# A change to a kernel

A Trainium2 kernel in raw Bass. Each change is traced through the code before it is run; then its result is given, and at the end why.

## The inputs

From the reference program:

~~~python
D_MODEL = 1024
BATCH = 1
SEQ = 1024
DEPTH = 1
GDN_HEADS = 4
GDN_HEAD_DIM = 128
GDN_WIDTH = GDN_HEADS * GDN_HEAD_DIM
GDN_CONV = 4
GDN_CHUNK = 64
DIL_HEADS = 8
DIL_HEAD_DIM = 64
DIL_WIDTH = DIL_HEADS * DIL_HEAD_DIM
DIL_PATTERNS = ((128, 1), (512, 4), (2048, 16))
BAND_BLOCK = 128
MIX_WIDTH = GDN_WIDTH + DIL_WIDTH
IN_COLS = 3 * GDN_WIDTH + GDN_WIDTH + 2 * GDN_HEADS + 3 * DIL_WIDTH
D_FF = 2816
FFN_CONV = 3
EPS = 1e-6
D_MIX = D_MODEL
D_A = D_MIX // 2
D_B = D_MIX - D_A
CHUNK = 128
H_A = 4
HD_A = D_A // H_A
H_B = 4
HD_B = D_B // H_B
CONV_W = 31
D_FF_2 = 4 * D_MODEL
IN_COLS_2 = 2 * D_A + 2 * D_B
_drawn_inputs = setup_inputs
def setup_inputs(seed=0):
    out = dict(first_inputs(seed))
    for name, value in second_inputs(seed + 1).items():
        if name != "x":
            out[name + "_2"] = value
    return out
def setup_inputs(seed=0):
    import zlib
    import numpy as np
    out = dict(_drawn_inputs(seed))
    spreads = {}
    factors = {'norm1_w': 3.159,
     'gdn_norm_w': 5.619,
     'norm2_w': 3.696,
     'sgu_ln_g_2': 4.012,
     'sgu_ln_b_2': 8.0,
     'conv_b_2': 3.793,
     'conv_ln_g_2': 2.751,
     'conv_ln_b_2': 7.267}
    for name, (base, spread) in spreads.items():
        noise = np.random.default_rng([zlib.crc32(name.encode()), seed]).standard_normal(out[name].shape)
        drawn = base * np.exp(spread * noise) if base else spread * noise
        out[name] = __import__('jax').numpy.asarray(drawn.astype(out[name].dtype))
    for name, factor in factors.items():
        out[name] = (out[name] * factor).astype(out[name].dtype)
    return out
~~~

## The kernel

This version passes the check below. Parts that the changes do not touch are left out, as marked.

~~~python
from contextlib import ExitStack
import numpy as np
import concourse.bass as bass
from concourse import mybir
F32 = mybir.dt.float32
F32R = mybir.dt.float32r
ACT = mybir.ActivationFunctionType
ALU = mybir.AluOpType
AX_X = mybir.AxisListType.X
P = 128
D = 1024
S = 1024
KT = D // P
TT = S // P
HALF = 512
EPS = 1e-6
# ... lines 17 to 24 left out
U_QKVB, U_QKV, U_Z, U_OUT1 = 0, 12, 24, 28
# ... lines 26 to 28 left out
C_N1, C_N2, C_NF, C_M1, C_M2, C_MF, C_CONV, C_CB, C_LG, C_LB = 0, 8, 16, 24, 32, 40, 48, 96, 100, 104
C_GN, C_FF01, C_FF2, C_C31 = 108, 128, 256, 384
C_SG, C_SB = 109, 113
T_EQ, T_IK, T_BP, T_G, T_NGC, T_NGAM, T_GE, T_KE, T_N = 0, 4, 8, 12, 16, 20, 24, 28, 32
# ... lines 33 to 60 left out
        self.tile, self.bank, self.act = {}, {}, {}
        self.singles, self.groups, self.shared = [], [], []
        self.at, self.matmul_us, self.vector_us = U_OUT1, 0.0, 0.0
# ... lines 64 to 85 left out
    def prep(self, k):
        if k < U_DENSE:
            self.put("high" if k in self.kept else "prep", k)
# ... lines 89 to 125 left out
    def down(self, f, a, p, stats=None):
# ... lines 127 to 146 left out
    def square(self, r, k):
        return ([("acc", r, k - 2)] if k >= 3 else []) + [("sq", r, k)]
# ... lines 149 to 264 left out
class Mixers:
    TILES = (4, 7, 0, 3), (5, 6, 1, 2)
# ... lines 267 to 380 left out
    def place(self):
        engine = {name: e for e, names in self.ON.items() for name in names}
        after = {stage: [] for stage in self.needs}
# ... lines 384 to 395 left out
        turn = {name: 0 for name in families}
# ... lines 397 to 399 left out
        self.at = {}
# ... lines 401 to 432 left out
def program(nc, a, out):
    ctx = ExitStack()
    with ctx:
# ... lines 436 to 439 left out
        def sb(name, shape, dt=F32, where=ctx):
            return where.enter_context(nc.sbuf_tensor(name, shape, dt))
        def sem(name):
            return ctx.enter_context(nc.semaphore(name))
        PS = ctx.enter_context(nc.psum_tensor("PS", [P, 8, HALF], F32))
        def acc(s):
            return PS[:, 2 * s:2 * s + 2, :].rearrange("p a b -> p (a b)")
# ... lines 447 to 450 left out
        par = sb("par", [P, 512])
        ident = sb("ident", [P, P])
        triu = sb("triu", [P, P])
        ones = sb("ones", [P, P])
        small = sb("small", [P, 256])
        bahl, baw = sb("bahl", [P, 8, 16], F32R), sb("baw", [P, 8, 8])
        bah, bal = bahl[:, :, 0:8], bahl[:, :, 8:16]
        tab = sb("tab", [P, TT, T_N])
        raw = sb("raw", [P, 2, D])
        wh, wl = sb("wh", [P, 4, D], F32R), sb("wl", [P, 4, D], F32R)
        hh, hl = sb("hh", [P, KT, S], F32R), sb("hl", [P, KT, S], F32R)
# ... lines 462 to 478 left out
        with ExitStack() as z:
            xin = sb("xin", [P, TT, D], where=z)
            pack = sb("pack", [P, 4, P], where=z)
        with ExitStack() as z:
            st = sb("st", [P, 4, S], where=z)
            cacc = sb("cacc", [P, 2, S], where=z)
            sqb = sb("sqb", [P, S], where=z)
            tmpt = cacc[:, 0, 0:HALF].rearrange("p (a b) -> p a b", b=64)
        with ExitStack() as z:
# ... lines 488 to 494 stand in the diff
            tail = sb("tail", [P, 2 * FF1, 2], where=z)
            gc, uc = sb("gc", [P, HALF], where=z), sb("uc", [P, HALF], where=z)
            nacc, sq = sb("nacc", [P, HALF], where=z), sb("sq", [P, HALF], where=z)
# ... lines 498 to 501 left out
            sgwt, bias = sb("sgwt", [P, GH, P], where=z), sb("bias", [P, GH, P], where=z)
            sgb, cs = sb("sgb", [P, HALF], where=z), sb("cs", [P, HALF], where=z)
        def whs(slot):
# ... lines 505 to 512 stand in the diff
            return 1 if r in (N_B, F_B, F_B + 1, N_B2, O_B) else 0
        def sums(r):
            return vg[:, 0] if r in (N_A, N_A2) else nacc[:]
# ... lines 516 to 539 left out
        def out_tile(t):
            return (vg if t < 2 else vt)[:, 2 * (t % 2):2 * (t % 2) + 2, :].rearrange("p a n -> p (a n)")
        def sent_before(k):
# ... lines 543 to 550 stand in the diff
            o_sq o_v o_sd o_r on_ready ot_mm og_ready oh_ready ol_ready
            vt_mm vb_ready s_mm s_max s_neg s_exp rd_ready s_even p_mm p_evac pv_mm b_hi b_lo
            x_done u_evac f_one f_two f_silu a_f a_hi a_lo r_relu d_mm q_sq q_acc q_cols q_v q_sd q_diag q_spread q_R
# ... lines 554 to 557 left out
        w_loaded = [sem(f"w_loaded{i}") for i in range(2)]
# ... lines 559 to 562 left out
        tile_moved = [sem(f"tile_moved{i}") for i in range(4)]
# ... lines 564 to 566 left out
        w_in, w_out, w_up, w_down = a["w_in"][0], a["w_out"][0], a["w_up"][0], a["w_down"][0]
        w_in2, w_out2, w_ff1, w_ff2 = a["w_in_2"][0], a["w_out_2"][0], a["w_ff1_2"][0], a["w_ff2_2"][0]
        def cols(w, c):
            return w.rearrange("(k p) n -> p k n", p=P)[:, :, bass.ds(c, P)]
# ... lines 571 to 584 left out
        def _(sp):
            def load(k, src, m=0, i=0, down=False):
                if k >= 2:
# ... lines 588 to 600 stand in the diff
            sp.dma_start(pack[C_CONV:C_CONV + 48, 0],
                         a["conv_qkv_w"][0].rearrange("a (r p) -> (a r) p", p=P)).then_inc(s["pack_loaded"], 16)
            for name, lo in (("conv_b_2", C_CB), ("conv_ln_g_2", C_LG), ("conv_ln_b_2", C_LB),
                             ("sgu_ln_g_2", C_SG), ("sgu_ln_b_2", C_SB)):
                sp.dma_start(pack[lo:lo + 4, 0], a[name][0].rearrange("(r p) -> r p", p=P)).then_inc(s["pack_loaded"], 16)
            sp.dma_start(pack[C_GN:C_GN + 1, 0], a["gdn_norm_w"]).then_inc(s["pack_loaded"], 16)
            ff = a["ffn_conv_w"][0].rearrange("a (r p) -> (a r) p", p=P)
# ... lines 608 to 617 stand in the diff
                    load(U_QKV + u, cols(w_in, (4 * i + u) * P), 4, i)
            def chunk(c):
                if c >= 2:
                    sp.wait_ge(s["og_ready"], c - 1)
                sp.dma_start(ch[:, c % 2], qkvz_s[:, :, c * P:(c + 1) * P]).then_inc(ch_loaded[c % 2], 16)
            def pair(i):
                if i >= 2:
                    sp.wait_ge(s["s_mm"], 12 * (i - 1))
                sp.dma_start(qkvb[i % 2][:], qkvb_s.rearrange("p (m t) s -> p m t s", m=3)[:, :, i, :]).then_inc(pair_loaded[i % 2], 16)
            for n in range(2):
                load(U_Z + n, cols(w_in, 1536 + P * n))
            sp.wait_ge(s["x_spilled"], 16)
# ... lines 630 to 663 left out
            def load(k, src, down=False):
                if k - 2 in kept:
                    sp.wait_ge(s["w_hi"], k - 1)
                else:
                    sp.wait_ge(s["w_lo"], dense.split_before(k - 1))
                dst = raw[:, k % 2] if down else raw[:, k % 2].rearrange("p (k n) -> p k n", k=KT)
                sp.dma_start(dst, src).then_inc(w_loaded[k % 2], 16)
                back(k - 1)
# ... lines 672 to 677 left out
            for stage in dense.order:
# ... lines 679 to 696 left out
                elif stage[0] == "group" and stage[4] == 0:
                    k, p = unit_of[("down",) + stage[1:4]], stage[3]
                    for m in range(2):
                        load(k + m, rows(w_down if stage[1] == 1 else w_ff2, (2 * p + m) * P), down=True)
            back(U_DENSE - 1)
            for b in range(4):
# ... lines 703 to 717 stand in the diff
            for i in range(3):
                for u in range(4):
                    pool.wait_ge(s["st_written"], 13 + u + 4 * i)
                    pool.dma_start(qkvz_s[:, bass.ds(4 * i + u, 1), :], st[:, u:u + 1]).then_inc(st_free[u], 16)
            nc.gpsimd.memset(G["TTf"][:], 0.0).then_inc(s["consts_set"], 1)
            nc.gpsimd.memset(G["St"][:], 0.0).then_inc(s["s_ready"], 1)
            for n in range(4):
                pool.wait_ge(s["st_written"], U_Z + n + 1)
                pool.dma_start(qkvz_s[:, 12 + n], st[:, n]).then_inc(st_free[n], 16)
            for b in range(4):
                pool.wait_ge(st_free[b], 16 * 7)
            pool.wait_ge(s["x_spilled"], 16)
# ... lines 730 to 732 left out
            for stage in dense.order:
# ... lines 734 to 744 left out
                elif stage[0] == "fturn":
                    a_, t = stage[1:]
                    pool.wait_ge(s["fin_evac"], count("fin_evac", *stage))
                    at = a_ * HALF + t * P
                    pool.dma_start(out[0, at:at + P, :], out_tile(t)).then_inc(out_moved[t], 16)
        @block.scalar
        def _(act):
            A = nc.scalar.activation
            def prep(k, slot, m=0, i=0):
                act.wait_ge(w_loaded[k % 2], 16 * (k // 2 + 1) + 8 * m * i)
# ... lines 755 to 797 stand in the diff
                      scale=par[:, bass.ds(C_CONV + 36 + 4 * i + u, 1)]).then_inc(s["tap0"], 1)
                    act.wait_ge(s["conv"], 12 * i + 3 * u + 3)
                    act.wait_ge(st_free[u], 48 + 16 * i)
                    if i < 2:
                        A(st[:, u], cacc[:, u % 2], ACT.Silu).then_inc(s["silu"], 1)
                        act.wait_ge(s["silu"], 4 * i + u + 1)
                        if i or u:
                            act.wait_ge(s["col_mm"], 4 * i + u)
# ... lines 806 to 819 stand in the diff
                    A(tmpt[:, 1], tmpt[:, 0], ACT.Sqrt).then_inc(s["tab_act"], 1)
                    act.wait_ge(s["tab_dve"], 2)
# ... lines 822 to 830 stand in the diff
                if name == "gam":
                    act.wait_ge(s["d_ready"], c + 1)
                    if c:
                        act.wait_ge(s["qd_ready"], c)
                    A(G["gam"][:], heads(1), ACT.Exp).then_inc(s["gam_ready"], 1)
                elif name == "E":
                    act.wait_ge(s["d_ready"], c + 1)
                    A(G["E"][:], G["E"][:], ACT.Exp).then_inc(s["e_ready"], 1)
# ... lines 839 to 885 left out
                elif name == "exp":
# ... lines 887 to 889 left out
                    A(soft(j)[:, e, 0:n], soft(j)[:, e, 0:n], ACT.Exp, bias=ac[:, 1, 2 * j + e:2 * j + e + 1],
                      accum_out=ac[:, 2, 2 * j + e:2 * j + e + 1]).then_inc(s["s_exp"], 1)
# ... lines 892 to 897 left out
                elif name == "pt":
                    j, m, e = stage[2:]
                    lo, hi, _ = mixers.keys(c, j, m)
# ... lines 901 to 905 left out
                elif name == "bhi":
                    j = stage[2]
                    at = mixers.TILES[p][j] * P
# ... lines 909 to 911 left out
            def evacuate(stage, dst, col, free, done_before):
                name, a_, j = stage
                J = j if name == "gate" else FF1 + j
                bank = PS[:, bank_of[stage][0], :]
# ... lines 916 to 930 left out
            for stage in dense.order:
# ... lines 932 to 1006 left out
                elif name == "dev":
# ... lines 1008 to 1013 left out
                    A(cs[:], vt[:, t], ACT.Square, bias=small[:, 40 + t:41 + t],
                      accum_out=small[:, 48 + t:49 + t]).then_inc(s["v_ssq"], 1)
# ... lines 1016 to 1057 left out
                elif name == "fcols":
                    act.wait_ge(s["q_v"], count("q_v", *stage))
                    A(small[:, 136:140], small[:, 128:132], ACT.Sqrt).then_inc(s["q_sd"], 1)
        @block.vector
        def _(dve):
            V_ = nc.vector
            TTo, STT, TS = V_.tensor_tensor, V_.scalar_tensor_tensor, V_.tensor_scalar
            chain = [0]
            def done(ins):
                chain[0] += 1
                ins.then_inc(s["v_chain"], 1)
                dve.wait_ge(s["v_chain"], chain[0])
# ... lines 1070 to 1135 stand in the diff
                            dve.wait_ge(s["conv"], 12 * i + 3 * u + d - 1)
# ... lines 1137 to 1143 stand in the diff
            dve.wait_ge(s["rows_loaded"], 32)
            TS(tmpt[:, 0].rearrange("p (t c) -> p t c", c=8), PS[:, 7, 0:96].rearrange("p (t c) -> p t c", c=12)[:, :, 1:9],
               EPS, None, ALU.add).then_inc(s["tab_dve"], 1)
# ... lines 1147 to 1152 left out
            STT(tmpt[:, 4, 32:64], tmpt[:, 4, 0:32], -1.0, tmpt[:, 4, 0:32], ALU.mult, ALU.max).then_inc(s["tab_dve"], 1)
            dve.wait_ge(s["tab_act"], 4)
# ... lines 1155 to 1169 left out
            done(TS(w, tmpt[:, 4, 0:32], 0.0, None, ALU.max))
            done(STT(pl, pl, 2.0, w, ALU.mult, ALU.add))
            done(STT(tab[:, :, T_G:T_G + 4], pl.rearrange("p (t c) -> p t c", c=4), -1.0,
# ... lines 1173 to 1180 stand in the diff
            done(V_.tensor_copy(ge, PS[:, 5, 32:64].rearrange("p (t c) -> p t c", c=4)))
            TTo(ke, ge, ngc, ALU.add).then_inc(s["tab_dve"], 1)
            dve.wait_ge(s["tab_act"], 7)
# ... lines 1184 to 1189 stand in the diff
                    last = STT(out[:, h], in0[:, h], tab[:, c, col + h:col + h + 1], in1(h), op0, op1)
                return last
            for stage in mixers.order["dve"]:
                name, c = stage[:2]
                p, i = c % 2, c // 2
                if name == "D":
# ... lines 1196 to 1198 left out
                    by_head(G["E"], heads(1), T_NGC, c, lambda h: neg[:], ALU.add, ALU.add).then_inc(s["d_ready"], 1)
# ... lines 1200 to 1278 left out
                elif name == "ttr":
                    j, m, e = stage[2:]
                    lo, hi, n = mixers.keys(c, j, m)
# ... lines 1282 to 1305 left out
                elif name == "blo":
                    j = stage[2]
                    at = mixers.TILES[p][j] * P
# ... lines 1309 to 1317 left out
            for stage in dense.order:
                name, a_ = stage[0], (stage[1] if len(stage) > 1 else None)
                bank = bank_of[stage][0] if stage in bank_of else None
# ... lines 1321 to 1344 left out
                elif name == "two":
                    J = stage[2]
                    dst = gc if J < FF1 else uc
# ... lines 1348 to 1371 left out
                elif name == "ax":
# ... lines 1373 to 1376 left out
                    col = (C_N2 if r in (N_A, N_B) else C_M1 if r in (F_A + 1, F_B + 1) else C_M2) + k
# ... lines 1378 to 1467 left out
                elif name == "fturn":
# ... lines 1469 to 1473 left out
                    two = PS[:, final_bank(a_, t):final_bank(a_, t) + 2, :].rearrange("p a n -> p (a n)")
                    STT(out_tile(t), two, small[:, 144 + t:145 + t], cg[:].rearrange("p a n -> p (a n)")[:, 0:D],
                        ALU.mult, ALU.mult).then_inc(s["fin_evac"], 1)
# ... lines 1477 to 1490 stand in the diff
                            last = mm(acc(bank)[:, t * HALF:(t + 1) * HALF], w(slot)[:, cut],
                                      h[:, kk, t * HALF:(t + 1) * HALF], start=kk == order[0] and n == 0,
                                      stop=kk == order[-1] and n == 2)
                last.then_inc(s["w_used"], 1)
            def down(k, slot, b, count, xw, m=0, i=0):
                pe.wait_ge(s["w_lo"], k + 1 + m * i)
                pe.wait_ge(s["a_lo"], count)
                for t in range(KT):
                    pe.wait_ge(s["x_written"], xw + t - 1)
                    cut = slice(t * P, t * P + P)
                    for n, (w, h) in enumerate(((whs, fh), (whs, fl), (wls, fh))):
                        for q in range(2):
                            last = mm(acc(2 + t % 2)[:, q * HALF:(q + 1) * HALF], w(slot)[:, cut],
                                      h[:, b, q * HALF:(q + 1) * HALF], start=n == 0, stop=n == 2)
                    last.then_inc(s["d_mm" if t < KT - 1 else "w_used"], 1)
            def columns(src, dst, stop):
# ... lines 1507 to 1522 stand in the diff
                    free(t)
                    for kk in range(KT):
                        cut = slice(kk * P, kk * P + P)
                        for n, (w, h) in enumerate(((wh, hh), (wl, hh), (wh, hl))):
# ... lines 1527 to 1553 stand in the diff
                    unit(U_QKV + u, u, u % 2, 4, i)
                    if 0 < 4 * i + u <= 8:
                        pe.wait_ge(s["st_written"], 12 + 4 * i + u)
# ... lines 1557 to 1559 left out
                        last.then_inc(s["col_mm"], 1)
# ... lines 1561 to 1566 left out
            last.then_inc(s["ba_mm"], 1)
            for n in range(4):
                pe.wait_ge(s["st_written"], U_Z + n - 1)
                unit(U_Z + n, n, n % 2)
                if n == 0:
                    pe.wait_ge(s["ba_copied"], 1)
                    for t in range(TT):
# ... lines 1574 to 1579 stand in the diff
            def four(bank, left, right):
                for h in range(GH):
                    last = mm(heads(bank)[:, h], left[:, h], right[:, h], start=True, stop=True)
# ... lines 1583 to 1595 left out
            for stage in mixers.order["pe"]:
                name, c = stage[:2]
                p, i = c % 2, c // 2
                q_, k_, v_ = ch[:, p, 0:4], ch[:, p, 4:8], ch[:, p, 8:12]
                if name == "gc":
# ... lines 1601 to 1607 stand in the diff
                elif name == "kk":
                    pe.wait_ge(s["gam_ready"], c + 1)
# ... lines 1610 to 1637 left out
                elif name == "join":
                    pe.wait_ge(s["lev_u"], 7 * c + 7)
                    for h in range(GH):
                        last = mm(corner[0:64, h], G["U"][64:128, h], G["TTT"][64:128, 1, h], start=True, stop=True)
                    last.then_inc(s["lev_w"], 1)
                elif name == "qk":
# ... lines 1644 to 1650 stand in the diff
                    pe.wait_ge(s["at_ready"], c + 1)
                    turn_tiles(2, k_).then_inc(s["kT_mm"], 1)
# ... lines 1653 to 1679 left out
                    turn_tiles(2, G["on"]).then_inc(s["ot_mm"], 1)
                elif name == "vt":
                    pe.wait_ge(pair_loaded[i % 2], 16 * (i // 2 + 1))
# ... lines 1683 to 1689 stand in the diff
                elif name == "sc":
                    j, m = stage[2:]
                    lo, hi, _ = mixers.keys(c, j, m)
                    at, k = mixers.TILES[p][j] * P, step(c, j, m)
# ... lines 1694 to 1697 left out
                    for e in range(2):
                        rows_ = slice(64 * e, 64 * e + 64)
# ... lines 1700 to 1702 left out
                elif name == "tr":
                    j, m = stage[2:]
                    lo, hi, _ = mixers.keys(c, j, m)
# ... lines 1706 to 1713 left out
                elif name == "pv":
                    j, m = stage[2:]
                    lo, hi, n = mixers.keys(c, j, m)
# ... lines 1717 to 1746 left out
            def half_unit(stage, a_):
                k, bank = unit_of[stage], PS[:, bank_of[stage][0], :]
# ... lines 1749 to 1758 left out
            def down_group(stage):
                fn, a_, p, t = stage[1:]
                k, bank = unit_of["down", fn, a_, p], PS[:, bank_of[stage][0], :]
# ... lines 1762 to 1844 left out
    at = np.arange(P)
    row, col = at[:, None] % 64, at[None, :64]
# ... lines 1847 to 1864 left out
~~~

## The check

Each version is built for the chip and then run in the instruction-level simulator with its race detector on. The run must end, and the outputs must be finite and agree with the reference within bounds. A version can fail by a data race, a semaphore race, a deadlock, NaN or inf, wrong values, a read of memory that it has not written, or a refusal by the build. The simulator fills memory that was never written with NaN and refuses most reads of bytes that still belong to an earlier tile.

## Change 1, to the kernel above

~~~diff
--- before.py
+++ after.py
@@ -488,7 +488,7 @@
             sb("before_sqt", [P, 11, S], where=z)
             sqt = sb("sqt", [P, 2, S], where=z)
             diag = sb("diag", [P, TT, P], where=z)
-            hf = sb("hf", [P, 2, S], where=z)
+            Rb = sb("Rb", [P, S], where=z)
         with ExitStack() as z:
             fh, fl = sb("fh", [P, 3, HALF], F32R, where=z), sb("fl", [P, 3, HALF], F32R, where=z)
             ubuf = sb("ubuf", [P, HALF + 2], where=z)
@@ -505,8 +505,6 @@
             return wh[:, slot]
         def wls(slot):
             return wl[:, slot]
-        def normed(k):
-            return (hf if k // 2 % 2 == 0 else sqt)[:, k % 2]
         def span(a):
             return slice(a * HALF, a * HALF + HALF)
         def half_of(r):
@@ -543,8 +541,8 @@
             return sum(1 for m in sent if m < k and m % 4 == k % 4)
         def final_bank(a, t):
             return 6 if a == 0 else (6, 0, 2, 4)[t]
-        names = """const_loaded rows_loaded pack_loaded par_mm par_ready consts_set xt_mm x_written x_spilled w_hi w_lo
-            w_used n_sq n_v n_sd n_diag n_R n_x n_hi n_lo n_lo_odd v_chain tap0 conv silu
+        names = """const_loaded rows_loaded pack_loaded triu_loaded n1_loaded par_mm par_ready consts_set xt_mm x_written x_spilled w_hi w_lo
+            w_used n_sq n_v n_sd n_diag n_R n_hi n_lo scaled x_one r_copied v_chain tap0 conv silu
             col_mm ba_loaded ba_hi ba_lo ba_mm ba_copied st_written phase_end tab_dve tab_act tab_mm tables_loaded
             gc_mm d_ready gam_ready e_ready kk_mm lt_ready i_ready lev_l lev_u lev_w lev_t tf_ready tx_ready
             z_loaded qk_mm at_ready kT_mm ke_ready vT_mm v_ready qd_ready ks_mm r_ready u_mm u_ready o_mm su_mm s_ready
@@ -588,13 +586,9 @@
                     sp.wait_ge(s["w_lo"], k - 1 + m * i)
                 dst = raw[:, k % 2] if down else raw[:, k % 2].rearrange("p (k n) -> p k n", k=KT)
                 sp.dma_start(dst, src).then_inc(w_loaded[k % 2], 16)
-            for i in range(4):
-                sp.dma_start(xin[:, 2 * i:2 * i + 2], a["x"][0].rearrange("(t p) d -> p t d", p=P)[:, 2 * i:2 * i + 2])\
-                    .then_inc(tile_moved[i], 16)
-            for dst, src in ((ident, a["c_ident"]), (triu, a["c_triu"])):
-                sp.dma_start(dst[:], src).then_inc(s["const_loaded"], 16)
-            n = 0
-            for name, lo in (("norm1_w", C_N1), ("norm2_w", C_N2), ("final_norm_w", C_NF), ("norm1_g_2", C_M1),
+            sp.dma_start(ident[:], a["c_ident"]).then_inc(s["const_loaded"], 16)
+            sp.dma_start(pack[C_N1:C_N1 + 8, 0], a["norm1_w"][0].rearrange("(r p) -> r p", p=P)).then_inc(s["n1_loaded"], 16)
+            for name, lo in (("norm2_w", C_N2), ("final_norm_w", C_NF), ("norm1_g_2", C_M1),
                              ("norm2_g_2", C_M2), ("final_g_2", C_MF)):
                 v = a[name] if len(a[name].shape) == 1 else a[name][0]
                 sp.dma_start(pack[lo:lo + 8, 0], v.rearrange("(r p) -> r p", p=P)).then_inc(s["pack_loaded"], 16)
@@ -608,10 +602,12 @@
             sp.dma_start(pack[0:88, 1], ff[0:88, :]).then_inc(s["pack_loaded"], 16)
             sp.dma_start(pack[0:44, 2], ff[88:132, :]).then_inc(s["pack_loaded"], 16)
             sp.dma_start(pack[0:124, 3], a["conv_w_2"][0].rearrange("a (r p) -> (a r) p", p=P)).then_inc(s["pack_loaded"], 16)
+            load(U_QKVB + 1, cols(w_in, 2056 + P))
+            sp.dma_start(triu[:], a["c_triu"]).then_inc(s["triu_loaded"], 16)
             for dst, src in ((small[:, 0:4], a["dt_bias"][0]), (small[:, 4:8], a["a_log"][0])):
                 sp.dma_start(dst, src.partition_broadcast(P)).then_inc(s["rows_loaded"], 16)
             sp.dma_start(baw[:], w_in.rearrange("(k p) n -> p k n", p=P)[:, :, 2048:2056]).then_inc(s["ba_loaded"], 16)
-            for n in range(12):
+            for n in range(2, 12):
                 load(U_QKVB + n, cols(w_in, 2056 + P * n))
             for i in range(3):
                 for u in range(4):
@@ -703,15 +699,10 @@
                 sp.wait_ge(out_moved[b], 32)
         @block.gpsimd
         def _(pool):
-            def norm_halves(q):
-                for k in range(1, KT, 2):
-                    pool.wait_ge(s["n_hi"], KT * q + k + 1)
-                    nc.gpsimd.tensor_tensor(hl[:, k], normed(k), hh[:, k].bitcast(F32), ALU.subtract).then_inc(s["n_lo_odd"], 1)
             nc.gpsimd.memset(ones[:], 1.0).then_inc(s["consts_set"], 1)
-            pool.wait_ge(s["const_loaded"], 32)
-            pool.wait_ge(s["x_written"], KT)
+            pool.wait_ge(s["x_written"], 12)
+            pool.wait_ge(s["x_one"], 4)
             pool.dma_start(x_s, x[:]).then_inc(s["x_spilled"], 16)
-            norm_halves(0)
             for n in range(12):
                 pool.wait_ge(s["st_written"], n + 1)
                 pool.dma_start(qkvb_s[:, n], st[:, n % 4]).then_inc(st_free[n % 4], 16)
@@ -755,43 +746,71 @@
                 if k >= 4:
                     act.wait_ge(s["w_used"], k - 3 + m * i)
                 A(whs(slot), raw[:, k % 2], ACT.Copy).then_inc(s["w_hi"], 1)
-            def square(r, k, xbase):
-                act.wait_ge(s["x_written"], xbase + k + 1)
-                if k >= 3:
-                    act.wait_ge(s["n_acc"], 7 * (r - 1) + k - 2)
-                A(sqt[:, k % 2] if k else nacc[:], x[:, k], ACT.Square).then_inc(s["n_sq"], 1)
-            def norm_root(r):
-                act.wait_ge(s["n_v"], r + 1)
-                A(small[:, 16:24], small[:, 8:16], ACT.Sqrt).then_inc(s["n_sd"], 1)
-            def norm_stats(r, xbase):
-                for k in range(KT):
-                    square(r, k, xbase)
-                norm_root(r)
-            def norm_halves(q):
-                for k in range(KT):
-                    act.wait_ge(s["n_x"], KT * q + k + 1)
-                    A(hh[:, k], normed(k), ACT.Copy).then_inc(s["n_hi"], 1)
-            for t in range(TT):
+            def square(t):
                 act.wait_ge(tile_moved[t // 2], 16)
                 if t:
                     act.wait_ge(s["n_sq"], t)
-                A(acc(3), xin[:, t], ACT.Square, accum_out=small[:, 200 + t:201 + t]).then_inc(s["n_sq"], 1)
-            norm_root(0)
+                A(sqt[:, t % 2], xin[:, t], ACT.Square, accum_out=small[:, 200 + t:201 + t]).then_inc(s["n_sq"], 1)
+            def copied(j):
+                if 8 <= j < 12:
+                    act.wait_ge(s["x_one"], j - 7)
+                else:
+                    act.wait_ge(s["x_written"], j + 1 if j < 8 else j - 3)
+            def copy(k):
+                act.wait_ge(s["xt_mm"], KT + k + 1)
+                A(x[:, k, span(1)], PS[:, 4 + k % 4, :], ACT.Copy).then_inc(s["x_one"], 1)
+            def high(j):
+                copied(j)
+                k, half = j % KT, span(j // KT)
+                A(hh[:, k, half], x[:, k, half], ACT.Copy, scale=par[:, C_N1 + k:C_N1 + k + 1]).then_inc(s["n_hi"], 1)
+            def tokens_in(i):
+                act.dma_start(xin[:, 2 * i:2 * i + 2], a["x"][0].rearrange("(t p) d -> p t d", p=P)[:, 2 * i:2 * i + 2])\
+                    .then_inc(tile_moved[i], 16)
+            tokens_in(0)
+            tokens_in(1)
+            act.dma_start(raw[:, 0].rearrange("p (k n) -> p k n", k=KT), cols(w_in, 2056)).then_inc(w_loaded[0], 16)
+            tokens_in(2)
+            tokens_in(3)
+            square(0)
+            square(1)
+            square(2)
             prep(0, 0)
-            norm_halves(0)
+            act.wait_ge(s["par_ready"], 1)
+            for j in range(4):
+                high(j)
             prep(1, 1)
+            high(4)
+            high(5)
+            square(3)
+            high(6)
+            high(7)
+            square(4)
+            for k in range(4):
+                copy(k)
+                high(KT + k)
+                if k == 1:
+                    square(5)
+            square(6)
+            high(12)
+            high(13)
+            square(7)
+            high(14)
+            high(15)
+            act.wait_ge(s["n_v"], 1)
+            A(small[:, 16:24], small[:, 8:16], ACT.Sqrt).then_inc(s["n_sd"], 1)
             act.wait_ge(s["ba_loaded"], 16)
             A(bah, baw[:], ACT.Copy).then_inc(s["ba_hi"], 1)
             for n in range(12):
                 prep(n + 2, (n + 2) % 4)
-                act.wait_ge(s["w_used"], n + 1)
+                act.wait_ge(s["scaled"], n + 1)
                 if n >= 4:
                     act.wait_ge(st_free[n % 4], 16 * (n // 4))
-                A(st[:, n % 4], acc(n % 2), ACT.Copy, scale=(0.125 if n < 4 else 1.0)).then_inc(s["st_written"], 1)
+                A(st[:, n % 4], acc(n % 2 if n != 2 else 2), ACT.Copy, scale=(0.125 if n < 4 else 1.0)).then_inc(s["st_written"], 1)
+            act.wait_ge(s["par_ready"], 5)
             for i in range(3):
                 for u in range(4):
                     prep(U_QKV + u + 2, (u + 2) % 4, 4, i)
-                    act.wait_ge(s["w_used"], U_QKV + u + 1 + 4 * i)
+                    act.wait_ge(s["scaled"], U_QKV + u + 1 + 4 * i)
                     if i == 2 and u >= 2:
                         act.wait_ge(s["st_written"], 11 + 4 * i + u)
                     A(cacc[:, u % 2], acc(u % 2), ACT.Copy,
@@ -806,14 +825,18 @@
                         A(sqb[:], st[:, u], ACT.Square).then_inc(s["st_written"], 1)
                     else:
                         A(st[:, u], cacc[:, u % 2], ACT.Silu).then_inc(s["st_written"], 1)
-            act.wait_ge(s["ba_mm"], 1)
+            act.wait_ge(s["scaled"], U_Z + 1)
             act.wait_ge(s["st_written"], U_Z)
             A(cacc[0:16, 1, :], acc(2)[0:16], ACT.Copy).then_inc(s["ba_copied"], 1)
             for n in range(4):
                 prep(U_Z + n + 2, (n + 2) % 4)
-                act.wait_ge(s["w_used"], U_Z + n + 1)
+                if n == 3:
+                    act.wait_ge(s["tab_dve"], 4)
+                    for dst, src, sign in ((T_NGAM, T_NGC, -1.0), (T_GE, T_GE, 1.0), (T_KE, T_KE, 1.0)):
+                        A(tab[:, :, dst:dst + 4], tab[:, :, src:src + 4], ACT.Exp, scale=sign).then_inc(s["tab_act"], 1)
+                act.wait_ge(s["scaled"], U_Z + n + 2)
                 act.wait_ge(st_free[n], 96)
-                A(st[:, n], acc(n % 2), ACT.Silu).then_inc(s["st_written"], 1)
+                A(st[:, n], sqb[:], ACT.Silu).then_inc(s["st_written"], 1)
                 if n == 0:
                     act.wait_ge(s["rows_loaded"], 32)
                     act.wait_ge(s["tab_dve"], 1)
@@ -822,9 +845,6 @@
                     A(tmpt[:, 3, 0:32], tmpt[:, 2, 0:32], ACT.Sigmoid).then_inc(s["tab_act"], 1)
                     A(tmpt[:, 5, 0:32], tmpt[:, 4, 32:64], ACT.Exp, scale=-1.0).then_inc(s["tab_act"], 1)
                     A(small[:, 24:28], small[:, 4:8], ACT.Exp).then_inc(s["tab_act"], 1)
-            act.wait_ge(s["tab_dve"], 4)
-            for dst, src, sign in ((T_NGAM, T_NGC, -1.0), (T_GE, T_GE, 1.0), (T_KE, T_KE, 1.0)):
-                A(tab[:, :, dst:dst + 4], tab[:, :, src:src + 4], ACT.Exp, scale=sign).then_inc(s["tab_act"], 1)
             for stage in mixers.order["act"]:
                 name, c = stage[:2]
                 p, i = c % 2, c // 2
@@ -1070,66 +1090,67 @@
             def prep(k, slot, m=0, i=0):
                 dve.wait_ge(s["w_hi"], k + 1 + m * i)
                 TTo(wls(slot), raw[:, k % 2], whs(slot).bitcast(F32), ALU.subtract).then_inc(s["w_lo"], 1)
-            def add_square(r, k):
-                if k < 1:
-                    return
-                dve.wait_ge(s["n_sq"], KT * r + k + 1)
-                if k > 1:
-                    dve.wait_ge(s["n_acc"], 7 * (r - 1) + k - 1)
-                TTo(nacc[:], nacc[:], sqt[:, k % 2], ALU.add).then_inc(s["n_acc"], 1)
-            def norm_inverse(r):
-                if r:
-                    dve.wait_ge(s["n_cols"], r)
-                else:
-                    dve.wait_ge(s["n_sq"], TT)
-                TS(small[:, 8:16], PS[:, 5, 0:8] if r else small[:, 200:208], 1.0 / D, EPS, ALU.mult, ALU.add).then_inc(s["n_v"], 1)
-                dve.wait_ge(s["n_sd"], r + 1)
+            def copy(j):
+                dve.wait_ge(s["xt_mm"], j + 1)
+                V_.tensor_copy(x[:, j % KT, span(j // KT)], PS[:, 4 + j % 4, :]).then_inc(s["x_written"], 1)
+            def low(j):
+                k, half = j % KT, span(j // KT)
+                dve.wait_ge(s["n_hi"], j + 1)
+                STT(hl[:, k, half], x[:, k, half], par[:, C_N1 + k:C_N1 + k + 1], hh[:, k, half].bitcast(F32),
+                    ALU.mult, ALU.subtract).then_inc(s["n_lo"], 1)
+            def norm_mean():
+                dve.wait_ge(s["n_sq"], TT)
+                TS(small[:, 8:16], small[:, 200:208], 1.0 / D, EPS, ALU.mult, ALU.add).then_inc(s["n_v"], 1)
+            def norm_diagonal():
+                dve.wait_ge(s["n_sd"], 1)
                 done(V_.reciprocal(small[:, 24:32], small[:, 16:24]))
-            def norm_diagonal(r):
-                norm_inverse(r)
                 TTo(diag[:], again(ident[:], TT), first(small[:, 24:32], P), ALU.mult).then_inc(s["n_diag"], 1)
-            def norm_factor(r):
-                norm_diagonal(r)
-                dve.wait_ge(s["n_R"], r + 1)
-            def norm_halves(q, col):
-                for k in range(KT + 1):
-                    if k < KT:
-                        if k >= 4:
-                            dve.wait_ge(s["n_lo" if k % 2 == 0 else "n_lo_odd"], KT // 2 * q + k // 2 - 1)
-                        STT(normed(k), x[:, k], par[:, col + k:col + k + 1], acc(3), ALU.mult, ALU.mult).then_inc(s["n_x"], 1)
-                    if k % 2 == 1:
-                        dve.wait_ge(s["n_hi"], KT * q + k)
-                        TTo(hl[:, k - 1], normed(k - 1), hh[:, k - 1].bitcast(F32), ALU.subtract).then_inc(s["n_lo"], 1)
-            def norm_in_place(col, r=None):
-                for k in range(KT):
-                    STT(x[:, k], x[:, k], par[:, col + k:col + k + 1], acc(3), ALU.mult, ALU.mult).then_inc(s["x_written"], 1)
-                    if r is not None:
-                        add_square(r, k - 1)
-                if r is not None:
-                    add_square(r, KT - 1)
-            dve.wait_ge(s["const_loaded"], 32)
+            def by_token_scale(dst, src, k):
+                dve.wait_ge(s["w_used"], k)
+                TTo(dst, src, Rb[:], ALU.mult).then_inc(s["scaled"], 1)
             dve.wait_ge(s["par_mm"], 1)
-            V_.tensor_copy(par[:, 0:117], PS[:, 4, 0:117]).then_inc(s["par_ready"], 1)
-            V_.tensor_copy(par[:, 128:216], PS[:, 4, 128:216]).then_inc(s["par_ready"], 1)
-            V_.tensor_copy(par[:, 256:300], PS[:, 4, 256:300]).then_inc(s["par_ready"], 1)
-            V_.tensor_copy(par[:, 384:508], PS[:, 4, 384:508]).then_inc(s["par_ready"], 1)
-            for k in range(KT):
-                dve.wait_ge(s["xt_mm"], k + 1)
-                V_.tensor_copy(x[:, k], acc(k % 2)).then_inc(s["x_written"], 1)
-                if k == 3:
-                    norm_diagonal(0)
+            V_.tensor_copy(par[:, 0:8], PS[:, 0, 0:8]).then_inc(s["par_ready"], 1)
+            dve.wait_ge(s["par_ready"], 1)
+            for j in range(4):
+                copy(j)
             prep(0, 0)
+            for j in range(4, 8):
+                copy(j)
+            low(0)
+            prep(1, 1)
+            for j in range(1, 8):
+                low(j)
+            copy(12)
+            low(8)
+            copy(13)
+            low(9)
+            copy(14)
+            copy(15)
+            norm_mean()
+            low(10)
+            low(11)
+            norm_diagonal()
+            for j in range(12, 16):
+                low(j)
             dve.wait_ge(s["n_R"], 1)
-            dve.wait_ge(s["par_ready"], 4)
-            norm_halves(0, C_N1)
-            prep(1, 1)
+            V_.tensor_copy(Rb[:], acc(3)).then_inc(s["r_copied"], 1)
+            dve.wait_ge(s["r_copied"], 1)
             dve.wait_ge(s["ba_hi"], 1)
             TTo(bal, baw[:], bah.bitcast(F32), ALU.subtract).then_inc(s["ba_lo"], 1)
             for n in range(12):
                 prep(n + 2, (n + 2) % 4)
+                by_token_scale(acc(n % 2 if n != 2 else 2), acc(n % 2 if n != 2 else 2), n + 1)
+                if n == 4:
+                    dve.wait_ge(s["par_mm"], 2)
+                    V_.tensor_copy(par[:, 8:117], PS[:, 6, 8:117]).then_inc(s["par_ready"], 1)
+                    V_.tensor_copy(par[:, 128:216], PS[:, 6, 128:216]).then_inc(s["par_ready"], 1)
+                    V_.tensor_copy(par[:, 256:300], PS[:, 6, 256:300]).then_inc(s["par_ready"], 1)
+                    V_.tensor_copy(par[:, 384:508], PS[:, 6, 384:508]).then_inc(s["par_ready"], 1)
+                    dve.wait_ge(s["par_ready"], 5)
             for i in range(3):
                 for u in range(4):
                     prep(U_QKV + u + 2, (u + 2) % 4, 4, i)
+                    by_token_scale(acc(u % 2), acc(u % 2), U_QKV + 4 * i + u + 1)
                     dve.wait_ge(s["tap0"], 4 * i + u + 1)
                     for d in range(1, 4):
                         if d > 1:
@@ -1137,7 +1158,12 @@
                         STT(cacc[:, u % 2, d:S], acc(u % 2)[:, 0:S - d],
                             par[:, bass.ds(C_CONV + 12 * (3 - d) + 4 * i + u, 1)], cacc[:, u % 2, d:S],
                             ALU.mult, ALU.add).then_inc(s["conv"], 1)
+            dve.wait_ge(s["ba_mm"], 1)
+            TTo(acc(2)[0:16], acc(2)[0:16], Rb[0:16], ALU.mult).then_inc(s["scaled"], 1)
             prep(U_Z + 2, 2)
+            dve.wait_ge(s["st_written"], U_Z)
+            dve.wait_ge(s["col_mm"], 8)
+            by_token_scale(sqb[:], acc(0), U_Z + 1)
             dve.wait_ge(s["st_written"], U_Z)
             dve.wait_ge(s["col_mm"], 8)
             dve.wait_ge(s["ba_mm"], 2)
@@ -1173,8 +1199,11 @@
                      again(small[:, 24:28], TT), ALU.mult, ALU.mult))
             dve.sem_inc(s["tab_dve"], 1)
             prep(U_Z + 3, 3)
-            for n in range(2):
-                prep(U_OUT1 + n, n)
+            dve.wait_ge(s["st_written"], U_Z + 1)
+            by_token_scale(sqb[:], acc(1), U_Z + 2)
+            prep(U_OUT1, 0)
+            dve.wait_ge(s["st_written"], U_Z + 2)
+            by_token_scale(sqb[:], acc(0), U_Z + 3)
             dve.wait_ge(s["tab_mm"], 1)
             ge, ke, ngam, ngc = (tab[:, :, n:n + 4] for n in (T_GE, T_KE, T_NGAM, T_NGC))
             done(TS(ngc, PS[:, 5, 0:32].rearrange("p (t c) -> p t c", c=4), -1.0, None, ALU.mult))
@@ -1184,6 +1213,9 @@
             done(TS(ngam, ngam, -1.0, None, ALU.mult))
             done(TTo(ke, ke, tab[:, :, T_BP:T_BP + 4], ALU.mult))
             TTo(identc[:], ident[:, 0:64], ident[:, 64:128], ALU.add).then_inc(s["i_ready"], 1)
+            prep(U_OUT1 + 1, 1)
+            dve.wait_ge(s["st_written"], U_Z + 3)
+            by_token_scale(sqb[:], acc(1), U_Z + 4)
             dve.wait_ge(s["tables_loaded"], 48)
             def by_head(out, in0, col, c, in1, op0, op1):
                 for h in range(GH):
@@ -1477,14 +1509,12 @@
         @block.tensor
         def _(pe):
             mm, tr = nc.tensor.matmul, nc.tensor.transpose
-            def unit(k, slot, bank, m=0, i=0, stats=None, mixed_last=False):
+            def unit(k, slot, bank, m=0, i=0, mixed_last=False):
                 pe.wait_ge(s["w_lo"], k + 1 + m * i)
                 order = [4, 5, 6, 7, 0, 1, 2, 3] if mixed_last else list(range(KT))
                 for kk in order:
                     if mixed_last and kk == 0:
                         pe.wait_ge(s["m_lo"], TT)
-                    if stats is not None:
-                        pe.wait_ge(s["n_lo" if kk % 2 == 0 else "n_lo_odd"], KT // 2 * stats + kk // 2 + 1)
                     cut = slice(kk * P, kk * P + P)
                     for n, (w, h) in enumerate(((whs, hh), (whs, hl), (wls, hh))):
                         for t in range(2):
@@ -1507,16 +1537,6 @@
                 for t in range(TT):
                     last = mm(dst(t), src[:, t * P:(t + 1) * P], ones[:, 0:1], start=True, stop=True)
                 last.then_inc(*stop)
-            def norm_columns(r):
-                pe.wait_ge(s["n_acc"], 7 * r)
-                columns(nacc, lambda t: PS[:, 5, t:t + 1], (s["n_cols"], 1))
-            def norm_factor(r):
-                if r:
-                    norm_columns(r)
-                pe.wait_ge(s["n_diag"], r + 1)
-                for t in range(2):
-                    last = mm(acc(3)[:, t * HALF:(t + 1) * HALF], ones[:], diag[:, 4 * t:4 * t + 4, :], start=True, stop=True)
-                last.then_inc(s["n_R"], 1)
             def tokens(u, dst, free):
                 pe.wait_ge(s["w_lo"], u + 4)
                 for t in range(TT):
@@ -1527,27 +1547,76 @@
                             last = mm(dst(t), h[:, kk, t * P:(t + 1) * P], w[:, :, cut], start=kk == 0 and n == 0,
                                       stop=kk == KT - 1 and n == 2)
                     yield last, t
-            pe.wait_ge(s["const_loaded"], 32)
-            pe.wait_ge(s["pack_loaded"], 16 * 16)
-            for n, r in enumerate((117, 88, 44, 124)):
-                last = tr(PS[:, 4, n * P:n * P + r], pack[0:r, n], ident[0:r, 0:r])
-            last.then_inc(s["par_mm"], 1)
-            for i in range(4):
-                pe.wait_ge(tile_moved[i], 16)
-            for k in range(KT):
-                if k >= 2:
-                    pe.wait_ge(s["x_written"], k - 1)
-                for t in range(TT):
-                    last = tr(acc(k % 2)[:, t * P:(t + 1) * P], xin[:, t, k * P:(k + 1) * P], ident[:])
+            pe.wait_ge(s["const_loaded"], 16)
+            pe.wait_ge(s["n1_loaded"], 16)
+            tr(PS[:, 0, 0:8], pack[0:8, 0], ident[0:8, 0:8]).then_inc(s["par_mm"], 1)
+            def turn(j):
+                if 4 <= j < 12:
+                    pe.wait_ge(s["x_written"], j - 3)
+                elif j >= 12:
+                    pe.wait_ge(s["x_one"], j - 11)
+                for t in range(4):
+                    at = 4 * (j // KT) + t
+                    last = tr(PS[:, 4 + j % 4, t * P:(t + 1) * P], xin[:, at, j % KT * P:(j % KT + 1) * P], ident[:])
                 last.then_inc(s["xt_mm"], 1)
+            def product(n, w, h, j, start=False, stop=False):
+                k, half = j % KT, span(j // KT)
+                return mm(PS[:, 2 * n + j // KT, :], w[:, k * P:(k + 1) * P], h[:, k, half], start=start, stop=stop)
+            def with_high(n, j):
+                pe.wait_ge(s["n_hi"], j + 1)
+                product(n, whs(n), hh, j, start=j % KT == 0)
+            def with_low(n, j):
+                pe.wait_ge(s["n_lo"], j + 1)
+                product(n, wls(n), hh, j)
+                return product(n, whs(n), hl, j, stop=j % KT == KT - 1)
+            pe.wait_ge(tile_moved[0], 16)
+            pe.wait_ge(tile_moved[1], 16)
+            for j in range(4):
+                turn(j)
+            pe.wait_ge(s["par_ready"], 1)
+            pe.wait_ge(s["w_hi"], 1)
+            for j in range(KT):
+                with_high(0, j)
+                if j < 4:
+                    turn(4 + j)
+            pe.wait_ge(tile_moved[2], 16)
+            pe.wait_ge(tile_moved[3], 16)
+            for j in range(8, 12):
+                turn(j)
+            pe.wait_ge(s["w_hi"], 2)
+            for j in range(KT):
+                with_high(1, j)
+            pe.wait_ge(s["w_lo"], 2)
+            for j in range(KT):
+                with_low(0, j)
+                with_low(1, j)
+            for j in range(KT, 2 * KT):
+                with_high(0, j)
+                with_high(1, j)
+                if j < 12:
+                    turn(4 + j)
             pe.wait_ge(s["consts_set"], 1)
-            pe.wait_ge(s["x_written"], KT)
-            pe.wait_ge(s["par_ready"], 4)
-            norm_factor(0)
-            for n in range(12):
-                if n >= 2:
-                    pe.wait_ge(s["st_written"], n - 1)
-                unit(n, n % 4, n % 2, stats=0 if n == 0 else None)
+            pe.wait_ge(s["x_written"], 12)
+            for j in range(KT, 2 * KT):
+                if j == 13:
+                    pe.wait_ge(s["n_diag"], 1)
+                    for t in range(2):
+                        last = mm(acc(3)[:, t * HALF:(t + 1) * HALF], ones[:], diag[:, 4 * t:4 * t + 4, :], start=True, stop=True)
+                    last.then_inc(s["n_R"], 1)
+                for n in range(2):
+                    last = with_low(n, j)
+                    if j == 15:
+                        last.then_inc(s["w_used"], 1)
+            unit(2, 2, 2)
+            for n in range(3, 12):
+                pe.wait_ge(s["st_written"], n - 1)
+                unit(n, n % 4, n % 2)
+                if n == 4:
+                    pe.wait_ge(s["pack_loaded"], 16 * 15)
+                    pe.wait_ge(s["r_copied"], 1)
+                    for m, rows_ in enumerate((117, 88, 44, 124)):
+                        last = tr(PS[:, 6, m * P:m * P + rows_], pack[0:rows_, m], ident[0:rows_, 0:rows_])
+                    last.then_inc(s["par_mm"], 1)
             for i in range(3):
                 for u in range(4):
                     pe.wait_ge(s["st_written"], 11 + 4 * i + u)
@@ -1574,6 +1643,7 @@
                         last = tr(PS[:, 6, 16 * t:16 * t + 16], cacc[0:16, 1, t * P:(t + 1) * P], ident[0:16, 0:16])
                     last.then_inc(s["ba_mm"], 1)
                 elif n == 2:
+                    pe.wait_ge(s["triu_loaded"], 16)
                     pe.wait_ge(s["tab_dve"], 3)
                     mm(PS[:, 5, 0:32], triu[:], tab[:, :, T_G:T_G + 4], start=True, stop=True)
                     mm(PS[:, 5, 32:64], ones[:], tab[:, :, T_G:T_G + 4], start=True, stop=True).then_inc(s["tab_mm"], 1)
@@ -1601,7 +1671,7 @@
                     if c:
                         pe.wait_ge(s["lev_t"], 6 * c)
                     else:
-                        pe.wait_ge(s["st_written"], U_OUT1)
+                        pe.wait_ge(s["scaled"], U_OUT1 + 1)
                     for h in range(GH):
                         last = mm(heads(1)[:, h], tab[:, c, T_G + h:T_G + h + 1].broadcast_to([P, P]), triu[:], start=True, stop=True)
                     last.then_inc(s["gc_mm"], 1)
@@ -1644,7 +1714,7 @@
                     if c:
                         pe.wait_ge(s["og_ready"], c)
                     else:
-                        pe.wait_ge(s["st_written"], U_OUT1)
+                        pe.wait_ge(s["scaled"], U_OUT1 + 1)
                     pe.wait_ge(ch_loaded[p], 16 * (i + 1))
                     four(2, k_, q_).then_inc(s["qk_mm"], 1)
                 elif name == "kT":
@@ -1683,7 +1753,7 @@
                     if c:
                         pe.wait_ge(s["s_max"], 12 * c)
                     else:
-                        pe.wait_ge(s["st_written"], U_OUT1)
+                        pe.wait_ge(s["scaled"], U_OUT1 + 1)
                     for t in range(TT):
                         last = tr(PS[:, 3 + t // 4, (t % 4) * P:(t % 4 + 1) * P], qkvb[i % 2][:, 2, t * P:(t + 1) * P], ident[:])
                     last.then_inc(s["vt_mm"], 1)
~~~

### Trace

1. Hunks in order.
   - `hf` [P,2,S] becomes `Rb` [P,S] and `normed` goes.
   - Semaphores gained: `triu_loaded`, `n1_loaded`, `scaled`, `x_one`, `r_copied`. Lost: `n_x`, `n_lo_odd`.
   - SP no longer loads `xin` or unit 0. `norm1_w` gets its own semaphore, unit 1 is loaded early, and `triu` later.
   - Pool loses `norm_halves` and spills after `x_written` 12 and `x_one` 4.
   - ScalarE issues the `xin` and raw 0 DMAs, squares into `sqt`, makes `hh = x*w`, and copies four x halves.
   - VectorE copies the other twelve, makes `hl`, builds `Rb`, and scales every product.
   - TensorE turns x by halves into banks 4 to 7, accumulates units 0 and 1 in banks 0 to 3, puts unit 2 in `acc(2)`, and moves the par transposes to bank 6.
   - The first mixer stages wait on `scaled` 29 instead of `st_written` 28.

2. Algebra. Before, h = x·w·R entered the matmul. Now h = x·w enters, and R multiplies the output columns. In `acc` the free axis is tokens. `ones` times `diag` puts R of token t·128+j in every partition at that column, so `Rb` has the right layout. The twelve B units, the twelve conv units (scaled before the taps), the 16 ba rows and the four Z units are all scaled. None is scaled twice, and `Silu` for Z reads `sqb`, the scaled copy.

3. Pack count. Is 16·15 right? After `norm1_w` leaves there remain 5 norms, 1 conv, 5 small vectors, 1 `gdn_norm_w`, 2 ffn pieces and 1 conv31, which makes 15. The later transpose also reads rows 0:8, and TensorE has already waited `n1_loaded`. `const_loaded` 16 is now only `ident`. VectorE's use of `ident` in `diag` follows `par_mm`, which follows that wait. `triu` is waited for before its first printed matmul.

4. Banks during the x turns. Turn j writes bank 4+j%4.
   - j=4 waits `x_written` 1 (copy 0); j=8 waits `x_written` 5 (copy 4).
   - j=12 waits `x_one` 1, which is ScalarE's copy of j=8; j=15 waits 4.
   - The par transpose in bank 0 is read before `par_ready` 1, which TensorE waits for ahead of `with_high(0, 0)`.
   - `acc(3)` and `acc(2)` are reused only after `x_written` 12, which means copies 12 to 15 are done; copies 8 to 11 were covered by `x_one` 1..4.

   No bank is overwritten early.

5. Accumulation. Unit 0 uses banks 0 and 1, and unit 1 banks 2 and 3. j=0 starts the first of each pair and j=8 the second; the last `hl` product stops. There is one group per bank, and the turns go to other banks. The Trainium skill makes `first_mm` clear only its own bank on the written quadrants, so the interleaving does not destroy a partial sum.

6. Start-up deadlock. ScalarE squares 0, 1, 2 on tiles 0 and 1, does `prep(0, 0)`, then waits `par_ready`.
   - VectorE gets `par_mm` and copies 0 to 3; `high(0..3)` follow.
   - TensorE `with_high(0, 0)` then `turn(4)`, and so on to turn 7. VectorE copies 4 to 7, does `low(0)`, then `prep(1, 1)` after ScalarE's.
   - High 4 to 7 free the rest. Turns 8 to 11 feed ScalarE's `copy(0..3)` with `xt_mm` 9 to 12.
   - VectorE finishes `low(7)` before `copy(12)`. TensorE needs `n_lo` 8 before turn 12, so there is no cycle.
   - High 14 needs `x_written` 11, given by `copy(14)`, which needs turn 14 after `n_hi` 11. That was posted earlier.
   - `norm_mean` needs `n_sq` 8; `square(7)` precedes high 14. `n_sd` follows `n_v`, and `diag` precedes lows 12 to 15. TensorE asks for `n_diag` only at j=13.

   Both `n_hi` and `n_lo` rise in order of j, as the waits assume.

7. Weight slots. Raw 0 is loaded by ScalarE, then load 2 by SP after `w_lo` 1, which follows ScalarE's wait on `w_loaded[0]`. The two increments of that semaphore are therefore ordered. Load 1 goes to raw 1 with no wait needed. `prep(4)` to slot 0 waits `w_used` 1, posted by the last unit 0 product.

8. B units. Unit 3 in `acc(1)` waits `st_written` 2, unit 4 in `acc(0)` waits 3, unit 11 waits 10. Scale n waits `w_used` n+1; ScalarE reads after `scaled` n+1. At n=4 VectorE waits `par_mm` 2. TensorE sends it after unit 4, `pack_loaded` and `r_copied`; the latter was posted before the loop. Bank 6 is free because `Rb` was copied. ScalarE waits `par_ready` 5 before the conv scale reads.

9. Conv units. VectorE scales in place, ScalarE takes tap 0 after `scaled` 12+4i+u+1, and VectorE's taps wait `tap0`. That also closes the same-engine read after write, which the Trainium skill says needs a semaphore. TensorE reuses the bank after `st_written`.

10. Z phase values. `scaled` is 24, then 25 for ba, then 26 to 29. ScalarE waits U_Z+1=25 and U_Z+n+2=26..29. `sqb` is first overwritten after `col_mm` 8 and `st_written` 24, then after 25, 26, 27, so each Silu has read it. n=2 on TensorE needs `tab_dve` 3, which VectorE posts before `prep(U_Z + 3)`. At n=3 ScalarE waits `tab_dve` 4; VectorE reaches it after scale n=2 and `tab_mm`. The three exponentials raise `tab_act` to 7, then VectorE does `prep(U_OUT1 + 1)`, whose `w_hi` came earlier, and scale n=3. The loop closes without a cycle.

11. Mixer start. `scaled` 29 means the last read of `acc(0)` and `acc(1)` is over, so banks 1, 2 and 3 may be written. The last Silu may still read `sqb` and write `st`, but the printed mixer stages do not name those buffers.

12. Space and aliasing. In its stack `sqt` begins at 44 KiB, `diag` at 52 and `Rb` at 56 to 60 KiB. `xin` and `pack` end at 34 KiB, and `st`, `cacc`, `sqb` at 28 KiB. So a late read of `pack` beside `st` is safe, and squares in `sqt` miss `xin`. The first `st` write follows `scaled` 1, hence all turns. The placement of the `G` tiles and of the other mixer buffers is left out; `Rb` now lives until `scaled` 29, longer than `hf` did, and a clash there cannot be shown.

13. Operands. Each new VectorE scale has one PSUM input plus `Rb` in SBUF, fp32 output. Pool touches no PSUM. `n_x`, `n_lo_odd` and `normed` have no remaining printed reader.

14. No fault follows from the printed lines. The riskiest new access is the reuse of `sqb` between VectorE and ScalarE, closed by `dve.wait_ge(s["st_written"], U_Z + 3)` and its fellows. The remaining doubt is the unseen placement against `Rb`. The forecast is a pass.

Verdict before the run: it passes the check (chance of passing: 79 in 100).

### Result

The version passed the check. It also gave the right result on a Trainium2 chip.

## Why change 1 passed

A near version failed with a semaphore race:

~~~text
SemaphoreRace: SP (I-70) increments semaphore 100:const_loaded from 16 to 32 and is not ordered after PE (I-10691)'s wait for it >= 16, which can be met by SP (I-52) (incremented it to 16) and also by this update: on hardware the wait may pass after either.
~~~

From that version to this one:

~~~diff
--- before.py
+++ after.py
@@ -542,5 +542,5 @@
         def final_bank(a, t):
             return 6 if a == 0 else (6, 0, 2, 4)[t]
-        names = """const_loaded rows_loaded pack_loaded n1_loaded par_mm par_ready consts_set xt_mm x_written x_spilled w_hi w_lo
+        names = """const_loaded rows_loaded pack_loaded triu_loaded n1_loaded par_mm par_ready consts_set xt_mm x_written x_spilled w_hi w_lo
             w_used n_sq n_v n_sd n_diag n_R n_hi n_lo scaled x_one r_copied v_chain tap0 conv silu
             col_mm ba_loaded ba_hi ba_lo ba_mm ba_copied st_written phase_end tab_dve tab_act tab_mm tables_loaded
@@ -604,5 +604,5 @@
             sp.dma_start(pack[0:124, 3], a["conv_w_2"][0].rearrange("a (r p) -> (a r) p", p=P)).then_inc(s["pack_loaded"], 16)
             load(U_QKVB + 1, cols(w_in, 2056 + P))
-            sp.dma_start(triu[:], a["c_triu"]).then_inc(s["const_loaded"], 16)
+            sp.dma_start(triu[:], a["c_triu"]).then_inc(s["triu_loaded"], 16)
             for dst, src in ((small[:, 0:4], a["dt_bias"][0]), (small[:, 4:8], a["a_log"][0])):
                 sp.dma_start(dst, src.partition_broadcast(P)).then_inc(s["rows_loaded"], 16)
@@ -1644,4 +1644,5 @@
                     last.then_inc(s["ba_mm"], 1)
                 elif n == 2:
+                    pe.wait_ge(s["triu_loaded"], 16)
                     pe.wait_ge(s["tab_dve"], 3)
                     mm(PS[:, 5, 0:32], triu[:], tab[:, :, T_G:T_G + 4], start=True, stop=True)
~~~

The delicate place is the early start. TensorE now begins after `pe.wait_ge(s["const_loaded"], 16)`, with `ident` alone, while `triu` is loaded later and first used in the Z phase.

In the near version the `triu` load also raised `const_loaded`. The message says SP (I-70) takes it from 16 to 32, SP (I-52) took it to 16, and PE's wait for 16 (I-10691) is not ordered before I-70. In SP's printed order the `triu` load comes eighteen instructions after the `ident` load, so I-52 is the `ident` load and I-70 the `triu` load, the one that the corrected line changes.

The deciding rule is in the message: the wait may be met by either update. The Trainium skill gives the reason. A DMA runs on up to sixteen engines that finish independently, and each raises the semaphore by one as its own data lands, so a second DMA's early increments can complete the count before the first DMA has landed.

Here `.then_inc(s["triu_loaded"], 16)` leaves `ident` as the only printed increment of `const_loaded`. `pe.wait_ge(s["triu_loaded"], 16)` then stands ahead of `mm(PS[:, 5, 0:32], triu[:], ...)`. The near diff adds that wait and removes none there.

The old kernel shared `const_loaded` safely because its readers waited for 32, the total of both loads. `n1_loaded` keeps `norm1_w` apart from the other fifteen `pack` loads in the same way.

The trace in hindsight. The forecast was right. Step 3 decided it: "`const_loaded` 16 is now only `ident`", with `triu` waited for before its printed matmul. It did not say why sharing would have failed, namely that either load's increments could meet the wait.

Recounted, the numbers hold: 15 `pack` loads; `scaled` 24, 25, then 26 to 29; offsets of 44, 52, 56 and 60 KiB against 34 and 28.

Steps 11 and 12 left open the unprinted placement of the `G` tiles and mixer buffers against `Rb`, `sqb` and `st`. The simulator pass settles that its checks found no clash there. The chip run separately gave the right result.

To carry over. When a change lets an engine start after the first of several DMAs that shared a semaphore, check that any later DMA's increment of the one waited on is ordered after that wait, or after the increments that the wait counts, and that each later load has its own wait before its first read.
